# A change to a kernel

A Trainium2 kernel in Tile for eight cores. Each change is traced through the code before it is run; then its result is given, and at the end why.

## The inputs

From the reference program:

~~~python
D_MODEL = 1024
BATCH = 1
SEQ = 512
DEPTH = 1
HEAD_DIM = 64
DIFF_HEADS = 8
DIFF_VDIM = 2 * HEAD_DIM
NSA_HEADS = 16
NSA_GROUPS = 4
NSA_HPG = NSA_HEADS // NSA_GROUPS
CMP_BLOCK = 32
CMP_STRIDE = 16
CMP_HIDDEN = 256
SEL_BLOCK = 64
SEL_TOP = 16
WINDOW = 512
FORCED_SCORE = 1e4
D_FF = 4 * D_MODEL
ROPE_THETA = 10000.0
EPS = 1e-6
Q_BLOCK = 128
DIFF_QK = DIFF_HEADS * 2 * HEAD_DIM
DIFF_V = DIFF_HEADS * DIFF_VDIM
NSA_Q = NSA_HEADS * HEAD_DIM
NSA_KV = NSA_GROUPS * HEAD_DIM
NSA_GATE = NSA_HEADS * 3
MERGE_GATE = 2 * D_MODEL
COLUMN_SPLITS = (DIFF_QK, DIFF_QK, DIFF_V, NSA_Q, NSA_KV, NSA_KV, NSA_KV, NSA_KV, NSA_KV, NSA_KV, NSA_GATE, MERGE_GATE)
D_IN = DIFF_QK * 2 + DIFF_V + NSA_Q + 6 * NSA_KV + NSA_GATE + MERGE_GATE
kernel_name = "hybrid_diffattn_nsa_gated_block"
~~~

The reference program's inputs, by name, type and shape, before any split over the cores:

~~~text
x: bfloat16 [1, 512, 1024]
ln_mix_g: bfloat16 [1, 1024]
w_in: bfloat16 [1, 1024, 7728]
diff_q_norm_g: bfloat16 [1, 64]
diff_k_norm_g: bfloat16 [1, 64]
diff_lambda_q1: bfloat16 [1, 64]
diff_lambda_k1: bfloat16 [1, 64]
diff_lambda_q2: bfloat16 [1, 64]
diff_lambda_k2: bfloat16 [1, 64]
diff_subln_g: bfloat16 [1, 128]
nsa_q_norm_g: bfloat16 [1, 64]
nsa_k_norm_g: bfloat16 [1, 3, 64]
cmp_pos_k: bfloat16 [1, 32, 64]
cmp_pos_v: bfloat16 [1, 32, 64]
cmp_k_w1: bfloat16 [1, 2048, 256]
cmp_k_w2: bfloat16 [1, 256, 64]
cmp_v_w1: bfloat16 [1, 2048, 256]
cmp_v_w2: bfloat16 [1, 256, 64]
w_proj_diff: bfloat16 [1, 1024, 1024]
w_proj_nsa: bfloat16 [1, 1024, 1024]
w_out: bfloat16 [1, 1024, 1024]
ln_mlp_g: bfloat16 [1, 1024]
w_mlp_up: bfloat16 [1, 1024, 4096]
w_mlp_down: bfloat16 [1, 4096, 1024]
~~~

## The kernel

This version passes the check below.

~~~python
import numpy as np
from concourse import mybir
import concourse.bass as bass
BF = mybir.dt.bfloat16
F16 = mybir.dt.float16
F32 = mybir.dt.float32
ALU = mybir.AluOpType
ACTF = mybir.ActivationFunctionType
AX = mybir.AxisListType
GROUPS = [list(range(8))]
EPS = 1e-6
NEG = -1.0e30
LAMBDA_INIT = 0.2
NT = 4
NBANK = 6
FIN_PE = 3
EVAC_ACT = [[0, 0, 1], [1, 0, 0], [0, 1, 0], [1, 1, 1]]
ORDER = """
g h0 g h1 h0 h1 h0 h2 h0 h1 h0 h2 q00 h3 h1 h2 h1 h2 h3 q00 v00 h2 v10 v00 q00 h3 v10 q00 q10 h3 q00 h3 v20 q10 q00 q10 ci v20 q10 q10 q10 q11 ci ci
v30 q11 q10 q11 v30 q01 q10 q11 q11 q30 q01 q01 q11 q01 q00 q11 q30 q01 hd0 q00 q11 q30 q01 q30 s00 hd0 hd1 s00 hd0 q30 q01 q21 q01 s00 hd1 s00 s00
v11 q21 lam hd1 s00 q30 s01 s00 q30 v11 q21 s00 lam q30 v31 v11 s01 q21 lam gt0 v11 s01 dc0 v31 s01 s01 hd1 dc0 q21 v31 s12 hd0 gt0 dc0 q21 s01 dc0
s12 v31 gt1 s01 gt0 s12 dc0 s12 s11 gt1 v01 s11 s12 s11 md0 v01 s11 v01 s01 v21 md0 v01 s02 s11 q20 s02 v21 gt1 s02 v21 s10 q31 s10 v21 s10 q20 s02
q20 q31 s02 q31 q20 s02 q21 q31 q20 s02 s10 s12 q31 s11 q21 s02 s10 s12 co s11 co s22 q31 q20 q31 s22 q20 q31 co q20 s10 s10 s10 s22 s31 dc1 s22 co
s22 s31 dc1 s20 co s31 s22 dc1 s31 s20 dc1 dc1 s31 s20 s22 s20 s23 s23 s20 s23 md1 s23 s23 s13 md1 s20 s13 s13 s03 s20 s13 s23 s13 s23 s20 s03 s03 s13
dc2 s21 s03 s03 s03 s21 dc2 s03 s21 s03 s13 s21 nc0 s30 s21 s32 s30 s12 nc0 s11 s21 dc2 s30 s21 nc0 s32 s30 s13 s31 nc1 s30 s31 s30 mn0 s32 s30 nc1
s21 mn0 s22 dc2 s32 nc1 s23 s30 dc2 nc2 s33 s32 s32 ot0 dc3 s32 s31 nc2 mn1 ot0 dc3 nc2 s33 md2 mn1 ot0 s32 dc3 md2 dc3 ot0 s33 ot0 s33 dc3 mn2 ot0
s33 s33 mn2 ot1 s33 s33 ot1 ml0 nc3 ot1 md3 ml0 nc3 ot1 md3 ot2 ml0 nc3 ml0 ot1 ot2 ot1 ot2 ml0 mn3 ml0 ml1 mn3 ml0 ot2 ml1 ot3 ot2 ot2 ml1 ot3 ml1
fn0 ot3 ot3 ml2 ot3 ot3 ml1 ml2 ml2 ml3 ml1 ml1 ml2 ml3 ml3 fn1 ml2 ml3 ml2 ml3 ml2 ml3 ml3 fn2 fn3 fn3
"""
def input_shard_spec():
    a = ("core_a", "core_b", "hbm")
    return {
        "w_mlp_up": (None, None, a),
        "w_mlp_down": (None, a, None),
        "w_proj_diff": (None, None, a),
        "w_proj_nsa": (None, None, a),
        "w_out": (None, None, a),
    }
def _tables():
    half = 32
    inv = (10000.0 ** (-np.arange(half, dtype=np.float32) / half)).astype(np.float32)
    pos = np.arange(512, dtype=np.float32)
    ang = pos[:, None] * inv[None, :]
    c, n = np.cos(ang), np.sin(ang)
    cs = np.stack([np.concatenate([c, c], 1), np.concatenate([-n, n], 1)], 1)
    cs = cs.reshape(4, 128, 2, 64).transpose(1, 0, 2, 3).astype(np.float16).copy()
    cen = np.arange(32, dtype=np.float32) * 16 + 15.5
    angc = cen[:, None] * inv[None, :]
    cc = np.concatenate([np.cos(angc), np.sin(angc)], 1).astype(np.float32)
    return cs, cc
def kernel(tc, ins, outs):
    nc = tc.nc
    V, A, P, T = nc.vector, nc.scalar, nc.gpsimd, nc.tensor
    cs_np, cc_np = _tables()
    cs_d = nc.inline_tensor(cs_np, name="ropecs")
    cc_d = nc.inline_tensor(cc_np, name="ropecc")
    from contextlib import ExitStack
    es = ExitStack()
    with es:
        cst = es.enter_context(tc.sbuf_pool(name="cst", bufs=1))
        wk = es.enter_context(tc.sbuf_pool(name="wk", bufs=4))
        psm = es.enter_context(tc.psum_pool(name="psm", bufs=1))
        def bank(name, tag="A", bufs=NBANK):
            return psm.tile([128, 512], F32, name=name, tag=tag, bufs=bufs)
        def bankT():
            return bank("pT")[:].bitcast(F16).rearrange("p (k n) -> p k n", k=8)
        pid = nc.sync.partition_id()
        grp = pid // 2
        A.preload_act_table_set("natural_log_exp_and_others")
        def bc(src, n):
            return src.broadcast_to([128, n])
        x = cst.tile([128, NT, 1024], BF, name="x")
        xd = ins["x"][0].rearrange("(t p) d -> p t d", p=128)
        grow = cst.tile([1, 1024], BF, name="grow")
        G = cst.tile([128, 8, 64], BF, name="G")
        cs = cst.tile([128, NT, 2, 64], F16, name="cs")
        W = ins["w_in"][0].rearrange("(k p) c -> p k c", p=128)
        wA = [cst.tile([128, 8, 256], BF, name=f"wA{i}") for i in range(2)]
        wV = [cst.tile([128, 8, 128], BF, name="wV0"), cst.tile([128, 8, 134], BF, name="wV1")]
        wC = cst.tile([128, 8, 128], BF, name="wC")
        wG = [cst.tile([128, 8, 128], BF, name=f"wG{i}") for i in range(2)]
        D = nc.sync.dma_start
        Q = nc.gpsimd.dma_start
        D(out=x[:, 0, :], in_=xd[:, 0, :])
        D(out=grow[:], in_=ins["ln_mix_g"][0:1, :])
        D(out=x[:, 1, :], in_=xd[:, 1, :])
        D(out=G[:, 0, :], in_=bc(ins["diff_q_norm_g"][0:1, :], 64))
        D(out=G[:, 2, :], in_=bc(ins["diff_k_norm_g"][0:1, :], 64))
        D(out=wA[0][:, :, 0:128], in_=W[:, :, bass.ds(pid * 128, 128)])
        D(out=G[:, 4, :], in_=bc(ins["nsa_q_norm_g"][0:1, :], 64))
        D(out=G[:, 6:8, :], in_=ins["nsa_k_norm_g"][0:1, 1:3, :].broadcast_to([128, 2, 64]))
        D(out=cs[:], in_=cs_d[:])
        D(out=x[:, 2, :], in_=xd[:, 2, :])
        D(out=wA[0][:, :, 128:256], in_=W[:, :, bass.ds(pid * 128 + 1024, 128)])
        D(out=x[:, 3, :], in_=xd[:, 3, :])
        D(out=wV[0][:], in_=W[:, :, bass.ds(pid * 128 + 2048, 128)])
        D(out=wC[:, :, 0:64], in_=W[:, :, bass.ds(grp * 64 + 4096, 64)])
        D(out=wC[:, :, 64:128], in_=W[:, :, bass.ds(grp * 64 + 4352, 64)])
        D(out=wA[1][:, :, 0:128], in_=W[:, :, bass.ds(pid * 128 + 3072, 128)])
        D(out=wA[1][:, :, 128:192], in_=W[:, :, bass.ds(grp * 64 + 4608, 64)])
        D(out=wA[1][:, :, 192:256], in_=W[:, :, bass.ds(grp * 64 + 5120, 64)])
        w1 = [cst.tile([128, 16, 256], BF, name=f"w1{i}") for i in range(2)]
        w2 = [cst.tile([128, 2, 64], BF, name=f"w2{i}") for i in range(2)]
        KX = [cst.tile([128, 16, 33], BF, name=f"KX{i}") for i in range(2)]
        pos = cst.tile([16, 2, 128], BF, name="pos")
        for i, sfx in enumerate("kv"):
            D(out=pos[:, i, :], in_=ins[f"cmp_pos_{sfx}"][0].rearrange("(j a) d -> j (a d)", a=2))
        for i, sfx in enumerate("kv"):
            D(out=w1[i][:], in_=ins[f"cmp_{sfx}_w1"][0].rearrange("(j p) h -> p j h", p=128))
        for i, sfx in enumerate("kv"):
            D(out=w2[i][:], in_=ins[f"cmp_{sfx}_w2"][0].rearrange("(m p) d -> p m d", p=128))
        D(out=wV[1][:, :, 0:64], in_=W[:, :, bass.ds(grp * 64 + 4864, 64)])
        D(out=wV[1][:, :, 64:128], in_=W[:, :, bass.ds(grp * 64 + 5376, 64)])
        D(out=wV[1][:, :, 128:134], in_=W[:, :, bass.ds(pid * 6 + 5632, 6)])
        gc = cst.tile([32, 64], BF, name="gc")
        D(out=gc[:], in_=ins["nsa_k_norm_g"][0, 0:1, :].broadcast_to([32, 64]))
        cc = cst.tile([32, 64], F32, name="cc")
        D(out=cc[:], in_=cc_d[:])
        lv = cst.tile([128, 4, 64], BF, name="lv")
        for i, n in enumerate(["diff_lambda_q1", "diff_lambda_k1", "diff_lambda_q2", "diff_lambda_k2"]):
            D(out=lv[:, i, :], in_=bc(ins[n][0:1, :], 64))
        slg = cst.tile([128, 1], BF, name="slg")
        D(out=slg[:], in_=ins["diff_subln_g"].rearrange("o d -> d o"))
        wpd = cst.tile([128, 8, 128], BF, name="wpd")
        wpn = cst.tile([128, 8, 128], BF, name="wpn")
        wo = cst.tile([128, 8, 128], BF, name="wo")
        wup = cst.tile([128, 8, 512], BF, name="wup")
        wdn = cst.tile([128, 4, 1024], BF, name="wdn")
        D(out=wG[0][:], in_=W[:, :, bass.ds(pid * 128 + 5680, 128)])
        D(out=wG[1][:], in_=W[:, :, bass.ds(pid * 128 + 6704, 128)])
        D(out=wpd[:], in_=ins["w_proj_diff"][0].rearrange("(k p) c -> p k c", p=128))
        D(out=wpn[:], in_=ins["w_proj_nsa"][0].rearrange("(k p) c -> p k c", p=128))
        xo = cst.tile([128, NT, 128], BF, name="xo")
        D(out=xo[:], in_=xd[:, :, bass.ds(pid * 128, 128)])
        D(out=wo[:], in_=ins["w_out"][0].rearrange("(k p) c -> p k c", p=128))
        mlgb = cst.tile([128, 128], BF, name="mlgb")
        D(out=mlgb[:], in_=ins["ln_mlp_g"][:, bass.ds(pid * 128, 128)].broadcast_to([128, 128]))
        D(out=wup[:], in_=ins["w_mlp_up"][0].rearrange("(k p) c -> p k c", p=128))
        D(out=wdn[:], in_=ins["w_mlp_down"][0].rearrange("(k p) c -> p k c", p=128))
        ident = cst.tile([128, 128], F16, name="ident")
        P.memset(ident[:], 1.0)
        P.affine_select(out=ident[:], in_=ident[:], pattern=[[-1, 128]], compare_op=ALU.is_equal, fill=0.0, base=0, channel_multiplier=1)
        ones1 = cst.tile([1, 128], BF, name="ones1")
        V.memset(ones1[:], 1.0)
        epsb = cst.tile([128, 1], F32, name="epsb")
        V.memset(epsb[:], EPS)
        b40 = cst.tile([128, 1], F32, name="b40")
        V.memset(b40[:], 40.0)
        mdiag = cst.tile([128, 128], BF, name="mdiag")
        P.memset(mdiag[:], 0.0)
        P.affine_select(out=mdiag[:], in_=mdiag[:], pattern=[[-1, 128]], compare_op=ALU.is_ge, fill=NEG, base=0, channel_multiplier=1)
        mcmp = cst.tile([128, NT, 31], BF, name="mcmp")
        P.memset(mcmp[:], 0.0)
        P.affine_select(out=mcmp[:], in_=mcmp[:], pattern=[[128, NT], [-16, 31]], compare_op=ALU.is_ge, fill=NEG, base=-31, channel_multiplier=1)
        for i in range(2):
            P.memset(KX[i][:, :, 31:33], 0.0)
        def rsqrt(out, ss, scale, parts=128):
            A.activation(out, ss, ACTF.Ln, scale=scale, bias=epsb[0:parts, :])
            A.activation(out, out, ACTF.Exp, scale=-0.5)
        gbc = cst.tile([128, 1024], BF, name="gbc")
        def gains():
            pg = [bank("mm"), bank("mm")]
            for h in range(2):
                T.matmul(pg[h][:], ones1[:], grow[:, h * 512:(h + 1) * 512], start=True, stop=True)
            yield
            for h in range(2):
                V.tensor_copy(gbc[:, h * 512:(h + 1) * 512], pg[h][:])
            yield
        for a in (0, 4):
            P.tensor_scalar(G[:, a, :], G[:, a, :], 0.125, None, ALU.mult)
        for a, b in ((1, 0), (3, 2), (5, 4)):
            P.tensor_copy(G[:, a, :], G[:, b, :])
        Gs = cst.tile([128, 8, 64], BF, name="Gs")
        P.tensor_copy(Gs[:, :, 0:32], G[:, :, 32:64])
        P.tensor_copy(Gs[:, :, 32:64], G[:, :, 0:32])
        Ct = [cst.tile([128, 512], F16, name=f"Ct{t}") for t in range(NT)]
        St = [cst.tile([128, 512], F16, name=f"St{t}") for t in range(NT)]
        def tables(t):
            e = P
            for o, g, i in ((Ct[t], G, 0), (St[t], Gs, 1)):
                e.tensor_tensor(o[:].rearrange("p (g d) -> p g d", d=64), g[:],
                                cs[:, t, i, :].unsqueeze(1).broadcast_to([128, 8, 64]), ALU.mult)
        hTs = [cst.tile([128, 4, 512], F16, name=f"hT{i}") for i in range(2)]
        def hT(k, tok=slice(0, 512)):
            return hTs[k // 4][:, k % 4, tok]
        def ht_tile(t):
            sq = wk.tile([128, 1024], BF, name="sqx", bufs=1)
            ss = wk.tile([128, 1], F32, name="ssx")
            A.activation(sq[:], x[:, t, :], ACTF.Square, accum_out=ss[:])
            rs = wk.tile([128, 1], F32, name="rsx")
            rsqrt(rs[:], ss[:], 1.0 / 1024)
            yield
            xn = wk.tile([128, 1024], F16, name="xn", bufs=2)
            V.tensor_scalar(xn[:], x[:, t, :], rs[:], None, ALU.mult)
            xg = wk.tile([128, 1024], F16, name="xg", bufs=2)
            V.tensor_tensor(xg[:], xn[:], gbc[:], ALU.mult)
            yield
            pt = [bankT(), bankT()]
            for k in range(8):
                T.transpose(pt[k // 4][:, k % 4, :], xg[:, k * 128:(k + 1) * 128], ident[:])
            yield
            V.tensor_copy(hTs[0][:, :, t * 128:(t + 1) * 128], pt[0][:, 0:4, :])
            yield
            A.copy(hTs[1][:, :, t * 128:(t + 1) * 128], pt[1][:, 0:4, :])
            yield
        qT = [cst.tile([128, 2, 512], F16, name="qT0"), cst.tile([128, 3, 512], F16, name="qT1")]
        v16 = [cst.tile([128, NT, 128], BF, name=f"v{i}") for i in range(2)]
        gates = cst.tile([128, NT, 6], F32, name="gates")
        def qk(t, h):
            tok = slice(t * 128, (t + 1) * 128)
            hs = slice(h * 256, (h + 1) * 256)
            pa = bank("mm")[:, 0:256]
            for k in range(8):
                T.matmul(pa, hT(k, tok), wA[h][:, k, :], start=k == 0, stop=k == 7)
            yield
            sq = wk.tile([128, 256], F32, name="sqq", bufs=3)
            A.activation(sq[:], pa, ACTF.Square)
            yield
            ss = wk.tile([128, 4], F32, name="ssq", bufs=4)
            V.tensor_reduce(ss[:], sq[:].rearrange("p (g d) -> p g d", d=64), axis=AX.X, op=ALU.add)
            yield
            rq = wk.tile([128, 4], F32, name="rq", bufs=4)
            rsqrt(rq[:], ss[:], 1.0 / 64)
            yield
            qn = wk.tile([128, 256], F16, name="qn", bufs=3)
            V.tensor_tensor(qn[:].rearrange("p (g d) -> p g d", d=64), pa.rearrange("p (g d) -> p g d", d=64),
                            rq[:].unsqueeze(2).broadcast_to([128, 4, 64]), ALU.mult)
            t1 = wk.tile([128, 256], F16, name="t1", bufs=3)
            t2 = wk.tile([128, 256], F16, name="t2", bufs=3)
            q4 = qn[:].rearrange("p (g h d) -> p g h d", h=2, d=32)
            s4 = St[t][:, hs].rearrange("p (g h d) -> p g h d", h=2, d=32)
            o4 = t2[:].rearrange("p (g h d) -> p g h d", h=2, d=32)
            P.tensor_tensor(o4[:, :, 1, :], q4[:, :, 0, :], s4[:, :, 1, :], ALU.mult)
            V.tensor_tensor(o4[:, :, 0, :], q4[:, :, 1, :], s4[:, :, 0, :], ALU.mult)
            V.tensor_tensor(t1[:], qn[:], Ct[t][:, hs], ALU.mult)
            yield
            rot = wk.tile([128, 256], F16, name="rot", bufs=4)
            V.tensor_tensor(rot[:], t1[:], t2[:], ALU.add)
            yield
            pt = bankT()
            T.transpose(pt[:, 0, :], rot[:, 0:128], ident[:])
            if h == 0:
                T.transpose(pt[:, 1, :], rot[:, 128:256], ident[:])
            else:
                for i in range(2):
                    src = rot[:, 128 + i * 64:192 + i * 64]
                    T.transpose(pt[0:64, 1 + i, :], src, ident[:])
                    T.transpose(pt[64:128, 1 + i, :], src, ident[:])
            yield
            A.copy(qT[h][:, :, tok], pt[:, 0:2 + h, :])
            yield
        def vproj(t, h):
            tok = slice(t * 128, (t + 1) * 128)
            n = 128 + 6 * h
            pb = bank("mm")
            for k in range(8):
                T.matmul(pb[:, 0:n], hT(k, tok), wV[h][:, k, :], start=k == 0, stop=k == 7)
            yield
            A.copy(v16[h][:, t, :], pb[:, 0:128])
            yield
            if h:
                th = wk.tile([128, 6], F32, name="thg")
                V.tensor_scalar(th[:], pb[:, 128:134], -40.0, None, ALU.max)
                yield
                A.activation(th[:], th[:], ACTF.Exp, scale=-1.0)
                A.activation(th[:], th[:], ACTF.Ln, bias=1.0)
                A.activation(gates[:, t, :], th[:], ACTF.Exp, scale=-1.0)
                yield
        nlam = cst.tile([128, 1], F32, name="nlam")
        slg8 = cst.tile([128, 1], F32, name="slg8")
        def lam():
            ljunk = cst.tile([128, 64], F32, name="ljunk")
            ls = cst.tile([128, 2], F32, name="ls")
            V.tensor_tensor_reduce(ljunk[:], lv[:, 0, :], lv[:, 1, :], 1.0, 0.0, ALU.mult, ALU.add, ls[:, 0:1])
            V.tensor_tensor_reduce(ljunk[:], lv[:, 2, :], lv[:, 3, :], 1.0, 0.0, ALU.mult, ALU.add, ls[:, 1:2])
            yield
            le = cst.tile([128, 2], F32, name="le")
            A.activation(le[:], ls[:], ACTF.Exp)
            yield
            V.scalar_tensor_tensor(nlam[:], le[:, 1:2], -LAMBDA_INIT, le[:, 0:1], ALU.add, ALU.subtract)
            V.tensor_scalar(slg8[:], slg[:], 1.0 - LAMBDA_INIT, None, ALU.mult)
            yield
        hid = [cst.tile([128, 2, 32], BF, name=f"hid{i}") for i in range(2)]
        vcm = cst.tile([64, 64], BF, name="vcm")
        kcT = cst.tile([128, 32], F16, name="kcT")
        kr = cst.tile([32, 128], F16, name="kr")
        def cmp_in():
            pkv = bank("mm")
            for k in range(8):
                T.matmul(pkv[:], wC[:, k, :], hT(k), start=k == 0, stop=k == 7)
            pp = bank("mm")
            for i in range(2):
                T.matmul(pp[:, i * 16:(i + 1) * 16], pos[:, i, :], ident[0:16, 0:16], start=True, stop=True)
            yield
            for i in range(2):
                V.tensor_copy(KX[i][:, :, 32], pp[:, i * 16:(i + 1) * 16])
            for i in range(2):
                for a in range(2):
                    src = pkv[i * 64:(i + 1) * 64, :].rearrange("p (n j a) -> p a j n", j=8, a=2)
                    V.tensor_copy(KX[i][a * 64:(a + 1) * 64, 0:8, 0:32], src[:, a])
                P.tensor_copy(KX[i][:, 8:16, 0:31], KX[i][:, 0:8, 1:32])
                yield
        def cmp_hid(i):
            ph = bank("mm")
            for m in range(2):
                for j in range(16):
                    T.matmul(ph[:, m * 64:m * 64 + 33], w1[i][:, j, m * 128:(m + 1) * 128], KX[i][:, j, :], start=j == 0, stop=j == 15)
            yield
            phv = ph[:, 0:128].rearrange("p (m n) -> p m n", m=2)
            pbias = wk.tile([128, 2], F32, name="pbias", bufs=2)
            V.tensor_copy(pbias[:], phv[:, :, 32])
            u = wk.tile([128, 2, 32], F32, name="gu", bufs=2)
            V.tensor_tensor(u[:], phv[:, :, 0:32], pbias[:].unsqueeze(2).broadcast_to([128, 2, 32]), ALU.add)
            u2 = wk.tile([128, 2, 32], F32, name="gu2", bufs=2)
            V.tensor_tensor(u2[:], u[:], u[:], ALU.mult)
            V.tensor_scalar(u2[:], u2[:], 0.044715, 1.0, ALU.mult, ALU.add)
            V.tensor_tensor(u2[:], u2[:], u[:], ALU.mult)
            V.tensor_scalar(u2[:], u2[:], -26.0, None, ALU.max)
            yield
            th = wk.tile([128, 2, 32], F32, name="gth", bufs=2)
            A.activation(th[:], u2[:], ACTF.Exp, scale=-2 * 0.7978845608028654)
            A.activation(th[:], th[:], ACTF.Ln, bias=1.0)
            A.activation(th[:], th[:], ACTF.Exp, scale=-1.0)
            yield
            V.tensor_tensor(hid[i][:], th[:], u[:], ALU.mult)
            yield
        def cmp_out():
            pc = [bank("mm"), bank("mm")]
            for i in range(2):
                for m in range(2):
                    T.matmul(pc[i][0:32, 0:64], hid[i][:, m, :], w2[i][:, m, :], start=m == 0, stop=m == 1)
            yield
            csq = wk.tile([32, 64], F32, name="csq", bufs=1)
            css = wk.tile([32, 1], F32, name="css", bufs=1)
            A.activation(csq[:], pc[0][0:32, 0:64], ACTF.Square, accum_out=css[:])
            crs = wk.tile([32, 1], F32, name="crs", bufs=1)
            rsqrt(crs[:], css[:], 1.0 / 64, 32)
            yield
            V.tensor_copy(vcm[0:32, :], pc[1][0:32, 0:64])
            kn = wk.tile([32, 64], F32, name="kn", bufs=1)
            V.scalar_tensor_tensor(kn[:], pc[0][0:32, 0:64], crs[:], gc[:], ALU.mult, ALU.mult)
            ka = wk.tile([32, 64], F32, name="ka", bufs=1)
            kb = wk.tile([32, 64], F32, name="kb", bufs=1)
            c2 = cc[:, 0:32].unsqueeze(1).broadcast_to([32, 2, 32])
            V.tensor_tensor(ka[:].rearrange("p (h d) -> p h d", h=2), kn[:].rearrange("p (h d) -> p h d", h=2), c2, ALU.mult)
            V.tensor_tensor(kb[:, 0:32], kn[:, 32:64], cc[:, 32:64], ALU.mult)
            V.tensor_tensor(kb[:, 32:64], kn[:, 0:32], cc[:, 32:64], ALU.mult)
            krv = kr[:].rearrange("p (d h e) -> p d h e", d=2, h=2)
            bca = lambda a: a.unsqueeze(1).broadcast_to([32, 2, 32])
            V.tensor_tensor(krv[:, :, 0, :], bca(ka[:, 0:32]), bca(kb[:, 0:32]), ALU.subtract)
            V.tensor_tensor(krv[:, :, 1, :], bca(ka[:, 32:64]), bca(kb[:, 32:64]), ALU.add)
            yield
            pt = bankT()
            T.transpose(pt[:, 0, 0:32], kr[:], ident[0:32, 0:32])
            yield
            V.tensor_copy(kcT[:], pt[:, 0, 0:32])
            yield
        sg = [cst.tile([128, 512], F16, name=f"sg{i}") for i in range(2)]
        def gate(i):
            pm = bank("mm")
            for k in range(8):
                T.matmul(pm[:], wG[i][:, k, :], hT(k), start=k == 0, stop=k == 7)
            yield
            e = wk.tile([128, 512], F32, name="ge", bufs=1)
            A.activation(e[:], pm[:], ACTF.Relu, bias=b40[:])
            yield
            A.activation(e[:], e[:], ACTF.Exp, scale=-1.0, bias=b40[:])
            A.activation(e[:], e[:], ACTF.Ln, bias=1.0)
            A.activation(sg[i][:], e[:], ACTF.Exp, scale=-1.0)
            yield
        YD = [cst.tile([128, 8, 128], BF, name=f"YD{t}") for t in range(NT)]
        YN = [cst.tile([128, 8, 128], BF, name=f"YN{t}") for t in range(NT)]
        MT = [x[:, t, :].rearrange("p (r c) -> p r c", r=8) for t in range(NT)]
        HT = [cst.tile([128, 8, 128], BF, name=f"HT{t}") for t in range(NT)]
        PR = [w1[t // 2][:].rearrange("p j h -> p (j h)")[:, t % 2 * 1040:t % 2 * 1040 + 1040].rearrange("p (s f) -> p s f", s=8) for t in range(NT)]
        def allgather(dst, src, stream):
            with tc.collective(replica_groups=GROUPS, shared_outs=[dst], sems=1, stream=stream) as c:
                (recv,) = c.sems
                inc = c.remote_dma_broadcast_einops(dst, src, remote_sem=recv, repeat="R p f -> S p R f")
                c.wait_inc(recv, inc, acquire=[dst])
        def alltoall(dst, src, stream):
            with tc.collective(replica_groups=GROUPS, shared_outs=[dst], sems=1, stream=stream) as c:
                (recv,) = c.sems
                inc = c.remote_dma_broadcast_einops(dst, src, remote_sem=recv, rearrange="R p (S f) -> S p R f")
                c.wait_inc(recv, inc, acquire=[dst])
        pc_ = {}
        ld_ = [cst.tile([128, 2], F32, name=f"ld{t}") for t in range(NT)]
        ln_ = [cst.tile([128, 6], F32, name=f"ln{t}") for t in range(NT)]
        po_ = {}
        def sc(t, pi):
            tok = slice(t * 128, (t + 1) * 128)
            n = (t + 1) * 128 if pi < 3 else 31
            q = qT[min(pi, 1)]
            s = [bank("S"), bank("S")]
            for i in range(2):
                r = slice(i * 64, (i + 1) * 64)
                if pi == 3:
                    k = kcT[r, 0:31]
                else:
                    k = qT[min(pi, 1)][r, max(pi, 1), 0:n]
                T.matmul(s[i][:, 0:n], q[r, 0, tok], k, start=True, stop=False)
            for i in range(2):
                if pi == 3:
                    T.matmul(s[i][:, 0:n], ident[:], mcmp[:, t, :], start=False, stop=True)
                else:
                    T.matmul(s[i][:, t * 128:n], ident[:], mdiag[:], start=False, stop=True)
            yield
            nm = [wk.tile([128, 1], F32, name="nm", bufs=8) for _ in range(2)]
            for i in range(2):
                V.tensor_reduce(nm[i][:], s[i][:, 0:n], axis=AX.X, op=ALU.max, negate=True)
                if pi == 3:
                    V.tensor_scalar(nm[i][:], nm[i][:], 1.0e20, None, ALU.min)
                yield
            p = wk.tile([128, 2, 32], F16, name="pc", bufs=2) if pi == 3 else wk.tile([128, 2, 512], F16, name="p", bufs=4)
            for i in range(2):
                A.activation(p[:, i, 0:n], s[i][:, 0:n], ACTF.Exp, bias=nm[i][:], accum_out=ln_[t][:, 2 * pi - 2 + i:2 * pi - 1 + i] if pi else ld_[t][:, i:i + 1])
                yield
            pt = bankT()
            if pi == 3:
                for i in range(2):
                    T.transpose(pt[0:31, i, :], p[:, i, 0:31], ident[:])
                yield
                pcs = wk.tile([31, 2, 128], F16, name="pcs", bufs=2)
                V.tensor_copy(pcs[:], pt[0:31, 0:2, :])
                yield
                pc_[t] = bank("pc")
                for i in range(2):
                    T.matmul(pc_[t][:, i * 64:(i + 1) * 64], pcs[:, i, :], vcm[0:31, :], start=True, stop=True)
                yield
                return
            m = t + 1
            for i in range(2):
                for kt in range(m):
                    T.transpose(pt[:, i * m + kt, :], p[:, i, kt * 128:(kt + 1) * 128], ident[:])
            yield
            pts = wk.tile([128, 8, 128], F16, name="ptd", bufs=2) if pi == 0 else wk.tile([128, 8, 128], F16, name="ptn", bufs=3)
            if EVAC_ACT[t][pi]:
                A.copy(pts[:, 0:2 * m, :], pt[:, 0:2 * m, :])
            else:
                V.tensor_copy(pts[:, 0:2 * m, :], pt[:, 0:2 * m, :])
            yield
            if (t, pi > 0) not in po_:
                po_[t, pi > 0] = bank("po", tag="pon" if pi else "pod", bufs=1)
            po = po_[t, pi > 0]
            w = 64 if pi else 128
            for i in range(2):
                o = po[:, max(pi - 1, 0) * 128 + i * w:max(pi - 1, 0) * 128 + (i + 1) * w]
                vs = slice((pi - 1) * 64, pi * 64) if pi else slice(0, 128)
                for kt in range(m):
                    T.matmul(o, pts[:, i * m + kt, :], v16[min(pi, 1)][:, kt, vs], start=kt == 0, stop=kt == t)
            yield
        def dcomb(t):
            po, l = po_[t, False], ld_[t]
            r = wk.tile([128, 2], F32, name="rd")
            V.tensor_scalar(r[:], l[:], 1e-30, None, ALU.max)
            V.reciprocal(r[:], r[:])
            nl = wk.tile([128, 1], F32, name="nl")
            V.tensor_scalar(nl[:], r[:, 1:2], nlam[:], None, ALU.mult)
            d1 = wk.tile([128, 128], F32, name="d1", bufs=2)
            V.tensor_scalar(d1[:], po[:, 0:128], r[:, 0:1], None, ALU.mult)
            od = wk.tile([128, 128], F32, name="od", bufs=3)
            V.scalar_tensor_tensor(od[:], po[:, 128:256], nl[:], d1[:], ALU.mult, ALU.add)
            yield
            dj = wk.tile([128, 128], F32, name="dj", bufs=1)
            dss = wk.tile([128, 1], F32, name="dss")
            A.activation(dj[:], od[:], ACTF.Square, accum_out=dss[:])
            drs = wk.tile([128, 1], F32, name="drs")
            rsqrt(drs[:], dss[:], 1.0 / 128)
            yield
            y = wk.tile([128, 128], F16, name="yd")
            V.tensor_scalar(y[:], od[:], drs[:], None, ALU.mult)
            yield
            pt = bankT()
            T.transpose(pt[:, 0, :], y[:], ident[:])
            yield
            yT = wk.tile([128, 128], BF, name="ydT")
            V.tensor_scalar(yT[:], pt[:, 0, :], slg8[:], None, ALU.mult)
            allgather(YD[t][:], yT[:], "yd")
            yield
        def ncomb(t):
            po, l, pc = po_[t, True], ln_[t], pc_[t]
            r = wk.tile([128, 6], F32, name="rn")
            V.tensor_scalar(r[:], l[:], 1e-30, None, ALU.max)
            V.reciprocal(r[:], r[:])
            gr = wk.tile([128, 3, 2], F32, name="gr")
            gv = gates[:, t, :].rearrange("p (h b) -> p b h", b=3)
            V.tensor_tensor(gr[:, 0:2, :], gv[:, 1:3, :], r[:, 0:4].rearrange("p (b h) -> p b h", b=2), ALU.mult)
            V.tensor_tensor(gr[:, 2, :], gv[:, 0, :], r[:, 4:6], ALU.mult)
            y = wk.tile([128, 128], F16, name="yn")
            for i in range(2):
                a1 = wk.tile([128, 64], F32, name="a1", bufs=2)
                V.tensor_scalar(a1[:], po[:, i * 64:i * 64 + 64], gr[:, 0, i:i + 1], None, ALU.mult)
                a2 = wk.tile([128, 64], F32, name="a2", bufs=2)
                V.scalar_tensor_tensor(a2[:], po[:, 128 + i * 64:192 + i * 64], gr[:, 1, i:i + 1], a1[:], ALU.mult, ALU.add)
                V.scalar_tensor_tensor(y[:, i * 64:i * 64 + 64], pc[:, i * 64:(i + 1) * 64], gr[:, 2, i:i + 1], a2[:], ALU.mult, ALU.add)
            yield
            pt = bankT()
            T.transpose(pt[:, 0, :], y[:], ident[:])
            yield
            yT = wk.tile([128, 128], BF, name="ynT")
            V.tensor_copy(yT[:], pt[:, 0, :])
            allgather(YN[t][:], yT[:], "yn")
            yield
        xm = [cst.tile([128, 128], F32, name=f"xm{t}") for t in range(NT)]
        prs = [cst.tile([128, 8, 130], BF, name=f"pr{t}") for t in range(NT)]
        aTs = {}
        md_ = {}
        def mix(t, i):
            tok = slice(t * 128, (t + 1) * 128)
            pp = bank("mm")
            w, Y = ((wpd, YD), (wpn, YN))[i]
            for k in range(8):
                T.matmul(pp[:, 0:128], w[:, k, :], Y[t][:, k, :], start=k == 0, stop=k == 7)
            yield
            m = wk.tile([128, 128], F32, name=f"mix{i}", bufs=4 - 2 * i)
            V.tensor_tensor(m[:], pp[:, 0:128], sg[i][:, tok], ALU.mult)
            if i == 0:
                md_[t] = m
            else:
                mT = wk.tile([128, 128], BF, name="mT")
                V.tensor_tensor(mT[:], md_[t][:], m[:], ALU.add)
                allgather(MT[t], mT[:], "m")
            yield
        def out(t):
            pr = prs[t]
            pq = bank("mm")
            T.matmul(pq[:, 0:128], ident[:], xo[:, t, :], start=True, stop=False)
            for k in range(8):
                T.matmul(pq[:, 0:128], MT[t][:, k, :], wo[:, k, :], start=False, stop=k == 7)
            yield
            hg = wk.tile([128, 128], F16, name="hg")
            V.tensor_tensor(hg[:], pq[:, 0:128], mlgb[:], ALU.mult)
            yield
            xss = wk.tile([128, 1], F32, name="xss")
            A.copy(xm[t][:], pq[:, 0:128])
            xj = wk.tile([128, 128], F32, name="xj", bufs=1)
            A.activation(xj[:], pq[:, 0:128], ACTF.Square, accum_out=xss[:])
            yield
            pt = bankT()
            T.transpose(pt[:, 0, :], hg[:], ident[:])
            yield
            hgT = wk.tile([128, 128], BF, name="hgT")
            V.tensor_copy(hgT[:], pt[:, 0, :])
            allgather(HT[t][:], hgT[:], "h")
            yield
            hi = wk.tile([128, 1], F32, name="hi")
            V.tensor_copy(pr[:, :, 128], xss[:].broadcast_to([128, 8]))
            V.tensor_copy(hi[:], pr[:, 0, 128:129])
            V.tensor_tensor(hi[:], xss[:], hi[:], ALU.subtract)
            V.tensor_copy(pr[:, :, 129], hi[:].broadcast_to([128, 8]))
            yield
        def mlp(t):
            pr = prs[t]
            pu = bank("mm")
            for m in range(4):
                for k in range(8):
                    T.matmul(pu[:, m * 128:(m + 1) * 128], wup[:, k, m * 128:(m + 1) * 128], HT[t][:, k, :], start=k == 0, stop=k == 7)
            yield
            rl = wk.tile([128, 512], BF, name="rl", bufs=2)
            A.activation(rl[:], pu[:], ACTF.Relu)
            yield
            aT = wk.tile([128, 512], BF, name="aT", bufs=2)
            V.tensor_tensor(aT[:], rl[:], rl[:], ALU.mult)
            yield
            pd = [bank("mm"), bank("mm")]
            for h in range(2):
                for m in range(4):
                    T.matmul(pd[h][:], aT[:, m * 128:(m + 1) * 128], wdn[:, m, h * 512:(h + 1) * 512], start=m == 0, stop=m == 3)
                yield
            V.tensor_copy(pr[:, 0:4, 0:128], pd[0][:].rearrange("p (s c) -> p s c", s=4))
            yield
            A.copy(pr[:, 4:8, 0:128], pd[1][:].rearrange("p (s c) -> p s c", s=4))
            alltoall(PR[t], pr[:].rearrange("p s f -> p (s f)"), "p")
            yield
        def fin(t):
            r2 = wk.tile([128, 1], F32, name="r2")
            if t < FIN_PE:
                q = PR[t]
                f4 = wk.tile([128, 4, 130], F32, name="f4", bufs=1)
                V.tensor_tensor(f4[:], q[:, 0:4, :], q[:, 4:8, :], ALU.add)
                f2 = wk.tile([128, 2, 130], F32, name="f2", bufs=1)
                V.tensor_tensor(f2[:], f4[:, 0:2, :], f4[:, 2:4, :], ALU.add)
                pf = wk.tile([128, 130], F32, name="f1", bufs=1)
                V.tensor_tensor(pf[:], f2[:, 0, :], f2[:, 1, :], ALU.add)
                V.tensor_tensor(r2[:], pf[:, 128:129], pf[:, 129:130], ALU.add)
            else:
                pf = bank("mm")
                for k in range(8):
                    T.matmul(pf[:, 0:130], ident[:], PR[t][:, k, :], start=k == 0, stop=k == 7)
                yield
                s2 = wk.tile([128, 2], F32, name="s2")
                V.tensor_copy(s2[:], pf[:, 128:130])
                V.tensor_tensor(r2[:], s2[:, 0:1], s2[:, 1:2], ALU.add)
            V.tensor_scalar(r2[:], r2[:], 1.0 / 1024, EPS, ALU.mult, ALU.add)
            V.reciprocal(r2[:], r2[:])
            ot = wk.tile([128, 128], BF, name="ot")
            V.scalar_tensor_tensor(ot[:], pf[:, 0:128], r2[:], xm[t][:], ALU.mult, ALU.add)
            OT = MT[t]
            allgather(OT, ot[:], "o")
            nc.sync.dma_start(out=outs[0][0, t * 128:(t + 1) * 128, :], in_=OT.rearrange("p r c -> p (r c)"))
            yield
        for t in range(NT):
            tables(t)
        chains = {"g": gains(), "lam": lam(), "ci": cmp_in(), "co": cmp_out()}
        for i in range(2):
            chains[f"hd{i}"] = cmp_hid(i)
            chains[f"gt{i}"] = gate(i)
        for t in range(NT):
            chains.update({f"h{t}": ht_tile(t), f"dc{t}": dcomb(t), f"nc{t}": ncomb(t), f"md{t}": mix(t, 0), f"mn{t}": mix(t, 1), f"ot{t}": out(t), f"ml{t}": mlp(t), f"fn{t}": fin(t)})
            for h in range(2):
                chains[f"q{t}{h}"] = qk(t, h)
                chains[f"v{t}{h}"] = vproj(t, h)
            for pi in range(4):
                chains[f"s{t}{pi}"] = sc(t, pi)
        E = mybir.EngineType
        with tc.manual_schedule(engines={E.PE, E.Activation, E.DVE}):
            for name in ORDER.split():
                next(chains[name])
~~~

## The check

Each version is built for the chip and then run in the instruction-level simulator with its race detector on. The run must end, and the outputs must be finite and agree with the reference within bounds. A version can fail by a data race, a semaphore race, a deadlock, NaN or inf, wrong values, a read of memory that it has not written, or a refusal by the build. The simulator fills memory that was never written with NaN and refuses most reads of bytes that still belong to an earlier tile. Tile gives a tile its slot at its first write; tiles of one tag take their slots in the order in which the code first writes them, while other ready work may be reordered; a deadlock over slots is found when the kernel is built. The race detector takes semaphore waits and drains, with what follows from them, as order. Queue order serves between TensorE's matmuls and transposes, except in the row-tile case below; on another engine it does not order a compute instruction's write after an earlier compute instruction's read, whatever the distance. It also counts as data races, when nothing orders them, two engines on one PSUM bank and 32-partition quadrant, reads included; two matmuls from different row tiles of one tiling mode into one bank and quadrant; and two Pool instructions in which different Q7 cores both read or both write the same 16 partitions, the cores being counted from each operand's start partition. A wait on an engine's compute instruction covers its earlier compute instructions. Most reads of SBUF or PSUM bytes last written under another tensor's name are refused, padding included.

## Change 1, to the kernel above

~~~diff
--- before.py
+++ after.py
@@ -14,17 +14,17 @@
 NT = 4
 NBANK = 6
 FIN_PE = 3
-EVAC_ACT = [[0, 0, 1], [1, 0, 0], [0, 1, 0], [1, 1, 1]]
+EVAC_ACT = [[0, 0, 0], [1, 1, 0], [1, 1, 1], [1, 1, 0]]
 ORDER = """
-g h0 g h1 h0 h1 h0 h2 h0 h1 h0 h2 q00 h3 h1 h2 h1 h2 h3 q00 v00 h2 v10 v00 q00 h3 v10 q00 q10 h3 q00 h3 v20 q10 q00 q10 ci v20 q10 q10 q10 q11 ci ci
-v30 q11 q10 q11 v30 q01 q10 q11 q11 q30 q01 q01 q11 q01 q00 q11 q30 q01 hd0 q00 q11 q30 q01 q30 s00 hd0 hd1 s00 hd0 q30 q01 q21 q01 s00 hd1 s00 s00
-v11 q21 lam hd1 s00 q30 s01 s00 q30 v11 q21 s00 lam q30 v31 v11 s01 q21 lam gt0 v11 s01 dc0 v31 s01 s01 hd1 dc0 q21 v31 s12 hd0 gt0 dc0 q21 s01 dc0
-s12 v31 gt1 s01 gt0 s12 dc0 s12 s11 gt1 v01 s11 s12 s11 md0 v01 s11 v01 s01 v21 md0 v01 s02 s11 q20 s02 v21 gt1 s02 v21 s10 q31 s10 v21 s10 q20 s02
-q20 q31 s02 q31 q20 s02 q21 q31 q20 s02 s10 s12 q31 s11 q21 s02 s10 s12 co s11 co s22 q31 q20 q31 s22 q20 q31 co q20 s10 s10 s10 s22 s31 dc1 s22 co
-s22 s31 dc1 s20 co s31 s22 dc1 s31 s20 dc1 dc1 s31 s20 s22 s20 s23 s23 s20 s23 md1 s23 s23 s13 md1 s20 s13 s13 s03 s20 s13 s23 s13 s23 s20 s03 s03 s13
-dc2 s21 s03 s03 s03 s21 dc2 s03 s21 s03 s13 s21 nc0 s30 s21 s32 s30 s12 nc0 s11 s21 dc2 s30 s21 nc0 s32 s30 s13 s31 nc1 s30 s31 s30 mn0 s32 s30 nc1
-s21 mn0 s22 dc2 s32 nc1 s23 s30 dc2 nc2 s33 s32 s32 ot0 dc3 s32 s31 nc2 mn1 ot0 dc3 nc2 s33 md2 mn1 ot0 s32 dc3 md2 dc3 ot0 s33 ot0 s33 dc3 mn2 ot0
-s33 s33 mn2 ot1 s33 s33 ot1 ml0 nc3 ot1 md3 ml0 nc3 ot1 md3 ot2 ml0 nc3 ml0 ot1 ot2 ot1 ot2 ml0 mn3 ml0 ml1 mn3 ml0 ot2 ml1 ot3 ot2 ot2 ml1 ot3 ml1
+g h0 g h1 h0 h2 h1 h0 h2 h1 h3 h0 h2 h1 h1 h3 h0 v10 h2 h3 h2 q10 v10 h3 h3 v20 q10 ci q10 v20 q10 q10 q11 q10 ci v30 ci q11 q01 v30 q11 q11 q30 q11
+q01 q01 q11 q10 q01 v00 q30 q01 q10 q11 v00 hd0 q11 q30 q01 q30 q30 q01 q21 q01 hd0 s01 q21 q30 s12 hd0 s01 q21 q30 s12 q30 q21 s01 hd1 s12 s01 q21
+s12 s01 lam v31 s12 hd1 v11 lam v31 s02 v11 v31 q21 hd1 s11 v11 s02 lam gt0 v31 s02 s11 v11 hd1 s02 s11 s02 hd0 s11 s11 s02 gt1 s02 gt0 gt0 co s01 v21
+co s01 s12 gt1 co q21 v21 q31 gt1 s12 co q00 v21 co q31 q21 q31 s13 v21 q20 s13 q31 s13 q00 q31 s13 v01 s13 q00 q20 q31 s23 q00 q20 s13 v01 s23 q20
+s02 s13 s01 s23 s11 q00 s23 s11 q20 q31 s23 q31 s22 v01 q00 v01 q20 s31 s22 s23 s22 q00 q00 s31 s22 q20 s23 q20 s31 s22 s31 s00 s22 s00 s31 s00 s00
+s20 s22 s20 s00 s20 s00 s03 s00 s20 s03 s00 s03 s20 dc0 s03 s10 s03 dc0 s21 s10 s10 s03 dc0 s10 s21 dc0 s10 s03 s21 s03 s10 nc0 s21 s20 s10 s20 s10
+dc0 s12 dc1 s21 s11 nc0 s13 s21 nc1 dc1 s20 md0 s21 s31 md0 s31 nc1 s22 dc1 s21 dc2 s30 s23 dc1 nc1 dc2 nc0 dc1 s30 s32 dc2 s30 dc2 dc2 s30 s32 mn0
+nc2 s30 s30 md1 s30 mn0 s31 s32 nc2 md2 md1 s30 s32 md2 nc2 mn1 dc3 s32 ot0 mn1 s33 dc3 s32 ot0 s33 ot0 mn2 s33 s32 s33 ot0 ot0 s33 s32 dc3 ot1 ot0
+mn2 s33 dc3 ot1 s33 ot1 dc3 s33 ml0 nc3 md3 ml0 nc3 ot1 md3 ot2 ml0 nc3 ml0 ot1 ot2 ot1 ot2 ml0 mn3 ml0 ml1 mn3 ml0 ot2 ml1 ot3 ot2 ot2 ml1 ot3 ml1
 fn0 ot3 ot3 ml2 ot3 ot3 ml1 ml2 ml2 ml3 ml1 ml1 ml2 ml3 ml3 fn1 ml2 ml3 ml2 ml3 ml2 ml3 ml3 fn2 fn3 fn3
 """
 def input_shard_spec():
@@ -373,16 +373,19 @@
         MT = [x[:, t, :].rearrange("p (r c) -> p r c", r=8) for t in range(NT)]
         HT = [cst.tile([128, 8, 128], BF, name=f"HT{t}") for t in range(NT)]
         PR = [w1[t // 2][:].rearrange("p j h -> p (j h)")[:, t % 2 * 1040:t % 2 * 1040 + 1040].rearrange("p (s f) -> p s f", s=8) for t in range(NT)]
+        last = []
+        def exchange(dst, src, stream, **pattern):
+            with tc.issue_after(last[-1]) if last else ExitStack():
+                with tc.collective(replica_groups=GROUPS, shared_outs=[dst], sems=1, stream=stream) as c:
+                    (recv,) = c.sems
+                    inc = c.remote_dma_broadcast_einops(dst, src, remote_sem=recv, **pattern)
+                    trigger = c.last_trigger.ins
+                    c.wait_inc(recv, inc, acquire=[dst])
+            last.append(trigger)
         def allgather(dst, src, stream):
-            with tc.collective(replica_groups=GROUPS, shared_outs=[dst], sems=1, stream=stream) as c:
-                (recv,) = c.sems
-                inc = c.remote_dma_broadcast_einops(dst, src, remote_sem=recv, repeat="R p f -> S p R f")
-                c.wait_inc(recv, inc, acquire=[dst])
+            exchange(dst, src, stream, repeat="R p f -> S p R f")
         def alltoall(dst, src, stream):
-            with tc.collective(replica_groups=GROUPS, shared_outs=[dst], sems=1, stream=stream) as c:
-                (recv,) = c.sems
-                inc = c.remote_dma_broadcast_einops(dst, src, remote_sem=recv, rearrange="R p (S f) -> S p R f")
-                c.wait_inc(recv, inc, acquire=[dst])
+            exchange(dst, src, stream, rearrange="R p (S f) -> S p R f")
         pc_ = {}
         ld_ = [cst.tile([128, 2], F32, name=f"ld{t}") for t in range(NT)]
         ln_ = [cst.tile([128, 6], F32, name=f"ln{t}") for t in range(NT)]
@@ -411,7 +414,7 @@
                 if pi == 3:
                     V.tensor_scalar(nm[i][:], nm[i][:], 1.0e20, None, ALU.min)
                 yield
-            p = wk.tile([128, 2, 32], F16, name="pc", bufs=2) if pi == 3 else wk.tile([128, 2, 512], F16, name="p", bufs=4)
+            p = wk.tile([128, 2, 32], F16, name="pc", bufs=4) if pi == 3 else wk.tile([128, 2, 512], F16, name="p", bufs=4)
             for i in range(2):
                 A.activation(p[:, i, 0:n], s[i][:, 0:n], ACTF.Exp, bias=nm[i][:], accum_out=ln_[t][:, 2 * pi - 2 + i:2 * pi - 1 + i] if pi else ld_[t][:, i:i + 1])
                 yield
@@ -420,7 +423,7 @@
                 for i in range(2):
                     T.transpose(pt[0:31, i, :], p[:, i, 0:31], ident[:])
                 yield
-                pcs = wk.tile([31, 2, 128], F16, name="pcs", bufs=2)
+                pcs = wk.tile([31, 2, 128], F16, name="pcs", bufs=4)
                 V.tensor_copy(pcs[:], pt[0:31, 0:2, :])
                 yield
                 pc_[t] = bank("pc")
@@ -440,7 +443,7 @@
                 V.tensor_copy(pts[:, 0:2 * m, :], pt[:, 0:2 * m, :])
             yield
             if (t, pi > 0) not in po_:
-                po_[t, pi > 0] = bank("po", tag="pon" if pi else "pod", bufs=1)
+                po_[t, pi > 0] = psm.tile([128, 256], F32, name="po", tag="pon" if pi else "pod", bufs=1)
             po = po_[t, pi > 0]
             w = 64 if pi else 128
             for i in range(2):
@@ -458,7 +461,7 @@
             V.tensor_scalar(nl[:], r[:, 1:2], nlam[:], None, ALU.mult)
             d1 = wk.tile([128, 128], F32, name="d1", bufs=2)
             V.tensor_scalar(d1[:], po[:, 0:128], r[:, 0:1], None, ALU.mult)
-            od = wk.tile([128, 128], F32, name="od", bufs=3)
+            od = wk.tile([128, 128], F32, name="od", bufs=4)
             V.scalar_tensor_tensor(od[:], po[:, 128:256], nl[:], d1[:], ALU.mult, ALU.add)
             yield
             dj = wk.tile([128, 128], F32, name="dj", bufs=1)
@@ -475,7 +478,7 @@
             yield
             yT = wk.tile([128, 128], BF, name="ydT")
             V.tensor_scalar(yT[:], pt[:, 0, :], slg8[:], None, ALU.mult)
-            allgather(YD[t][:], yT[:], "yd")
+            allgather(YD[t][:], yT[:], f"yd{t % 2}")
             yield
         def ncomb(t):
             po, l, pc = po_[t, True], ln_[t], pc_[t]
@@ -499,7 +502,7 @@
             yield
             yT = wk.tile([128, 128], BF, name="ynT")
             V.tensor_copy(yT[:], pt[:, 0, :])
-            allgather(YN[t][:], yT[:], "yn")
+            allgather(YN[t][:], yT[:], f"yn{t % 2}")
             yield
         xm = [cst.tile([128, 128], F32, name=f"xm{t}") for t in range(NT)]
         prs = [cst.tile([128, 8, 130], BF, name=f"pr{t}") for t in range(NT)]
@@ -519,7 +522,7 @@
             else:
                 mT = wk.tile([128, 128], BF, name="mT")
                 V.tensor_tensor(mT[:], md_[t][:], m[:], ALU.add)
-                allgather(MT[t], mT[:], "m")
+                allgather(MT[t], mT[:], f"m{t % 2}")
             yield
         def out(t):
             pr = prs[t]
@@ -533,7 +536,7 @@
             yield
             xss = wk.tile([128, 1], F32, name="xss")
             A.copy(xm[t][:], pq[:, 0:128])
-            xj = wk.tile([128, 128], F32, name="xj", bufs=1)
+            xj = wk.tile([128, 128], F32, name="dj", bufs=1)
             A.activation(xj[:], pq[:, 0:128], ACTF.Square, accum_out=xss[:])
             yield
             pt = bankT()
@@ -541,7 +544,7 @@
             yield
             hgT = wk.tile([128, 128], BF, name="hgT")
             V.tensor_copy(hgT[:], pt[:, 0, :])
-            allgather(HT[t][:], hgT[:], "h")
+            allgather(HT[t][:], hgT[:], f"h{t % 2}")
             yield
             hi = wk.tile([128, 1], F32, name="hi")
             V.tensor_copy(pr[:, :, 128], xss[:].broadcast_to([128, 8]))
@@ -570,7 +573,7 @@
             V.tensor_copy(pr[:, 0:4, 0:128], pd[0][:].rearrange("p (s c) -> p s c", s=4))
             yield
             A.copy(pr[:, 4:8, 0:128], pd[1][:].rearrange("p (s c) -> p s c", s=4))
-            alltoall(PR[t], pr[:].rearrange("p s f -> p (s f)"), "p")
+            alltoall(PR[t], pr[:].rearrange("p s f -> p (s f)"), f"p{t % 2}")
             yield
         def fin(t):
             r2 = wk.tile([128, 1], F32, name="r2")
@@ -596,12 +599,18 @@
             ot = wk.tile([128, 128], BF, name="ot")
             V.scalar_tensor_tensor(ot[:], pf[:, 0:128], r2[:], xm[t][:], ALU.mult, ALU.add)
             OT = MT[t]
-            allgather(OT, ot[:], "o")
+            allgather(OT, ot[:], f"o{t % 2}")
             nc.sync.dma_start(out=outs[0][0, t * 128:(t + 1) * 128, :], in_=OT.rearrange("p r c -> p (r c)"))
             yield
         for t in range(NT):
             tables(t)
-        chains = {"g": gains(), "lam": lam(), "ci": cmp_in(), "co": cmp_out()}
+        def busy(n):
+            while True:
+                for _ in range(n):
+                    T.matmul(filler, ident[:], ident[:], start=True, stop=True)
+                yield
+        chains = {f"f{n}": busy(n) for n in (1, 2, 4, 8)}
+        chains.update({"g": gains(), "lam": lam(), "ci": cmp_in(), "co": cmp_out()})
         for i in range(2):
             chains[f"hd{i}"] = cmp_hid(i)
             chains[f"gt{i}"] = gate(i)
~~~

### Trace

1. Hunks in order.
 - `EVAC_ACT`: engine of each `pts` evacuation. `ORDER`: trace order, hence PE, ACT and DVE order.
 - `exchange`: wraps both collectives in `issue_after(last[-1])`, saves `c.last_trigger.ins`.
 - `pc`, `pcs`: bufs 2 to 4. `po`: [128,256] instead of [128,512], same tags. `od`: 3 to 4. `xj`: moved to tag `dj`.
 - Streams: six names become twelve through `t % 2`.
 - `busy`: generators `f1`, `f2`, `f4`, `f8`, reading an undefined `filler`.

2. `EVAC_ACT[t][pi]` is read only after the `pi == 3` return, so three columns suffice. `A.copy` and `V.tensor_copy` take the same PSUM source and SBUF destination. Legal either way.

3. Does each chain get the right number of `next` calls? Yields: h 5, q 8, v0 2, v1 4, ci 3, hd 4, co 5, gt 3, s 8, dc 5, nc 3, md/mn 2, ot 6, ml 7, fn 1 (fn3 2). Counts: q00 has four calls in line 4 and four in line 5; s31 reaches 8 in line 8; ml0 has 7 in line 9; ml1 4+3; ot3 2+4; ml2 and ml3 7 each. None overruns, and no final step is missing.

4. Are reads traced after their writes?
 - `v10` first runs after h1's fifth call; `ci` follows the fifth calls of h0 to h3.
 - `hd0` follows ci's third; `co` follows hd0's fourth and hd1's fourth; `s13`, the first user of `kcT`, follows co's fifth.
 - `s02` call 8 needs `v16[1]` tile 0: v01's second call ends in line 4, the read opens line 5.
 - `s20` follows q00, q10 and q20 call 8. `s31` starts after q31 call 8.
 - `nc0` call 1 follows s02.8, s01.8, s03.8 and v01.4. `nc1` follows s12.8, s11.8, s13.8. `nc2` follows s22.8, s21.8, s23.8. `nc3` follows s31.8, s32.8, s33.8.
 - `mn0` follows nc0.3, though yn1 is now traced before yn0; YN tiles are separate, so the inversion alone moves no data.
 Every traced producer precedes its consumer.

5. Can tag `A` run out of its six slots? Tiles free at their last reader: q at calls 5 and 8, s at 4, 5 and 7, `pc_` at nc call 1.
 - Start: g1 2, g2 0, h0.3 2, h1.3 4, h0.4 3, h2.3 5, h1.4 4, h1.5 3, h0.5 2, v10.1 3, h2.4 2, h3.3 4.
 - Line 2: s01.1 3, s12.1 5, q30.7 6, q30.8 5, hd1.1 6, then s01.4 5. Six, not seven.
 - Line 4: after s23.1, live are q00, q20, v01, two s13-replacing s23 banks: 5. s13.6 makes 6. Line 5: s13.7 5, s11.6 6, q00.5 5, s23.4 4. Later q00.7 makes 6, q00.8 5.
 - Line 7: nc0 pt, nc1 pt, two s30 banks is 4; s23.8 adds `pc_[2]`, 5; dc1.4 6; nc1.3 5; nc0.3 4; dc1.5 3; s32.1 5; dc2.4 6; dc2.5 5.
 - Line 8: mn0 5, nc2.1 4, md1 5, md2 5. Line 9 never passes 3; the unchanged tail adds few.
 The peak is exactly 6, and each further allocation comes after a freeing reader.

6. `pod` and `pon` have one slot each. `pod`: s00.8, dc0.1, s10.8, dc1.1, s20.8, dc2.1, s30.8, dc3.1. `pon`: s02.8 and s01.8, nc0.1; s12.8 and s11.8, nc1.1; s22.8 and s21.8, nc2.1; s31.8 and s32.8, nc3.1. Strict alternation, no slot cycle. The new width covers the highest column, 128 + 128 = 256. A tile still pads to a bank: 6+1+1 = 8 banks.

7. SBUF tags under the new order.
 - `p` (4): after s11.4, live s01, s12, s02, s11 = 4; s02.6, s01.6, s12.6 and s11.6 free them before s22.4.
 - `ptn` (3): s02.7, s01.7, s12.7 fill it; s02.8 and s01.8 precede s11.7; s22.7 makes 3 with s12 and s11; s12.8, s11.8 precede s21.7; s31.7 makes 3, then s22.8.
 - `ptd` (2): s10.7 and s20.7 together, 2.
 - `xg` (2): h0.3 precedes h2.2; h1.3 precedes h3.2. `ge` (1): gt0.3 precedes gt1.2. `gu` (2): two users.
 - `mix0`, `od`, `pc`, `pcs` have four slots and four users.

8. `dj`: `dj[:]` and `xj[:]` are both [128,128] F32 ACT outputs nobody reads; only the accumulators are used. One slot turning over between ACT instructions, with the release tracked by the pool, holds no later reader back.

9. Space is close, so bytes per partition, 32-byte padded.
 - cst: inputs and weights through `xo` 74816; `mlgb` to `gbc` 3392 (78208); `Gs`, `Ct`, `St` 9216 (87424); `hTs`, `qT`, `v16` 15360 (102784); smalls through `kr` 1184 (103968); `sg` 2048; YD, YN, HT 24576; `ld`, `ln` 256; `xm` 2048; `prs` 8320. Sum 141216.
 - wk: through `ge` 25344; `nm`, `pc`, `p`, `pcs` 11008 (36352); `ptd`, `ptn` 10240 (46592); dcomb 6144 (52736); ncomb 3328 (56064); mix 4096 (60160); out 2304 (62464); mlp 4096 (66560); fin 4960 (71520).
 - Total 212736. The Trainium skill's SBUF page gives about 208 KiB usable on trn2. Growth is 256+1024+512−512 = 1280, leaving about 100 spare; merging `xj` into `dj` supplies the needed 512.

10. Could `issue_after` close a cycle? Collectives are traced yd0, yn1, yn0, yd1, yd2 and so on; each edge points back to an earlier trigger. Sources such as `yT` are produced by DVE in the same trace order, so no trigger waits on a later one. All cores trace one order, and ready signals are exempt. `trigger` is assigned inside the block before `last.append`. What `last_trigger` returns is not printed.

11. Streams: each collective still requests its own `recv` and waits on its own `inc` with `acquire=[dst]`; `src` buffers `ydT`, `ynT`, `mT`, `hgT`, `ot` have four slots, four uses. The Trainium skill does not say how many streams may exist. MT over `x` and PR over `w1` begin after h3.1/h3.2 and hd1.1.

12. `busy` names `filler`, but a generator body runs only at `next`, and ORDER contains no f1, f2, f4 or f8. No NameError.

13. Weighing: no fault is found. The riskiest places are the bank peak of 6, closed by the freeing calls such as `q30` call 8 before `hd1`, and the space margin of about 100 bytes. Unprinted collective internals remain. The forecast is a pass.

Verdict before the run: it passes the check (chance of passing: 82 in 100).

### Result

The version passed the check.

## Why change 1 passed

A near version deadlocked:

~~~text
concourse.bass_interp.DeadlockException: Deadlock detected!
Tile pcs_1132 (needed by I-1133, InstTensorCopy from kernel.py::427) is waiting for a slot of tag 'pcs' (without tag= or offset=, a tile's tag is its name) of pool 'wk' (bufs=2); all of that tag's slots are held by pcs_1022, pcs_945.
If the tiles on a line above must be live at the same time, raise bufs= for their tag or give some of them another tag.
Core 0, ins I-1134, InstTensorReduce from kernel.py::413 deadlocked waiting for instruction I-1133, InstTensorCopy from kernel.py::427 to start in instruction I-1134
[cut]
~~~

From that version to this one:

~~~diff
--- before.py
+++ after.py
@@ -415,5 +415,5 @@
                     V.tensor_scalar(nm[i][:], nm[i][:], 1.0e20, None, ALU.min)
                 yield
-            p = wk.tile([128, 2, 32], F16, name="pc", bufs=2) if pi == 3 else wk.tile([128, 2, 512], F16, name="p", bufs=4)
+            p = wk.tile([128, 2, 32], F16, name="pc", bufs=4) if pi == 3 else wk.tile([128, 2, 512], F16, name="p", bufs=4)
             for i in range(2):
                 A.activation(p[:, i, 0:n], s[i][:, 0:n], ACTF.Exp, bias=nm[i][:], accum_out=ln_[t][:, 2 * pi - 2 + i:2 * pi - 1 + i] if pi else ld_[t][:, i:i + 1])
@@ -424,5 +424,5 @@
                     T.transpose(pt[0:31, i, :], p[:, i, 0:31], ident[:])
                 yield
-                pcs = wk.tile([31, 2, 128], F16, name="pcs", bufs=2)
+                pcs = wk.tile([31, 2, 128], F16, name="pcs", bufs=4)
                 V.tensor_copy(pcs[:], pt[0:31, 0:2, :])
                 yield
@@ -462,5 +462,5 @@
             d1 = wk.tile([128, 128], F32, name="d1", bufs=2)
             V.tensor_scalar(d1[:], po[:, 0:128], r[:, 0:1], None, ALU.mult)
-            od = wk.tile([128, 128], F32, name="od", bufs=3)
+            od = wk.tile([128, 128], F32, name="od", bufs=4)
             V.scalar_tensor_tensor(od[:], po[:, 128:256], nl[:], d1[:], ALU.mult, ALU.add)
             yield
@@ -537,5 +537,5 @@
             xss = wk.tile([128, 1], F32, name="xss")
             A.copy(xm[t][:], pq[:, 0:128])
-            xj = wk.tile([128, 128], F32, name="xj", bufs=1)
+            xj = wk.tile([128, 128], F32, name="dj", bufs=1)
             A.activation(xj[:], pq[:, 0:128], ACTF.Square, accum_out=xss[:])
             yield
~~~

The easiest place to break is the `pcs` tag. Each tile is written at an `sc` chain's seventh call, `V.tensor_copy(pcs[:], pt[0:31, 0:2, :])`, and last read by the eighth call's matmuls. The new `ORDER` puts some eighth calls long after the seventh. s13's seventh call is early in the fifth line and s23's later in that line; s03's seventh is in the sixth. s13's and s23's eighth calls come only in the seventh line. At s03's seventh call, three `pcs` tiles are live.

The near version has `name="pcs", bufs=2`. Its message shows `pcs_1132`, needed by `InstTensorCopy` I-1133, waiting while `pcs_1022` and `pcs_945` hold both slots. These are likely s03, s23 and s13: the traced call after s03's seventh is s21's third, a `V.tensor_reduce`, matching I-1134. Under `tc.manual_schedule` the tensor engine reaches s03's eighth-call matmuls, which need this copy, before s13's eighth, which would free a slot. The cycle closes; that last link is likely, since the message is cut.

`name="pcs", bufs=4` gives each of the four users a slot. Three would fit the live count; three slots were not run. That one tag shares `bufs` slots, and that the next tile waits when all of them are held, is shown by the message; that a tile's release waits for all its accessors is Tile's own rule, which the message does not print.

The trace in hindsight. The forecast was right. Step 7 decided it: `pcs` has "four slots and four users", so no user waits for a slot. That closes the near version's fault, though the trace never found the three live tiles and step 13 named the bank peak as riskiest. The bank peak recounts to 6, the `p` and `ptn` peaks to 4 and 3, and the space total to 212736 bytes.

One label is off: step 5 counts `mn0` under line 8, but the first call, which brings the banks to 5, closes the seventh line; the count stands.

Steps 10 and 11 rested on unprinted collective internals: `last_trigger`, `issue_after` and the number of streams. The pass settles that the build accepts them and that the detector raises nothing on this run. It says nothing about the chip.

To carry over. When a hand-written order moves the last reader of a tag's tile later than other writers of that tag, count the tiles live between first write and last reader and compare with `bufs`; check also whether the freeing reader sits behind the waiting one's consumer on its engine.
